# A change to a kernel

A Trainium2 kernel in raw Bass. Each change is traced through the code before it is run; then its result is given, and at the end why.

## The inputs

From the reference program:

~~~python
D_MODEL = 1024
BATCH = 1
SEQ = 512
DEPTH = 2
DEC_BATCH = 8
DEC_SEQ = 4
PAST_LEN = 512
PAGE_SIZE = 128
N_MIXERS = 2
N_ATTN_LAYERS = (DEPTH + 1) // 2
N_REC_LAYERS = DEPTH // 2
N_HEADS = 16
HEAD_DIM = D_MODEL // N_HEADS
KV_GROUPS = 2
HEADS_PER_GROUP = N_HEADS // KV_GROUPS
CMP_BLOCK = 32
CMP_STRIDE = 16
CMP_HIDDEN = 256
SEL_BLOCK = 64
SEL_TOPK = 16
WINDOW = 512
Q_BLOCK = 64
NSA_Q_COLS = N_HEADS * HEAD_DIM
NSA_KV_COLS = 6 * KV_GROUPS * HEAD_DIM
NSA_IN_COLS = NSA_Q_COLS + NSA_KV_COLS + 3 * N_HEADS
ATTN_SCALE = HEAD_DIM ** -0.5
FORCE_SCORE = 1e6
NEG_INF = -1e30
D_RNN = D_MODEL
RG_BLOCKS = 4
RG_BLOCK_DIM = D_RNN // RG_BLOCKS
RG_CONV = 4
RG_C = 8.0
D_FF = 3 * D_MODEL
FFN_CONV = 3
D_PLE = 256
ALPHA = (2 * DEPTH) ** 0.25
BETA = (8 * DEPTH) ** -0.25
LN_EPS = 1e-5
kernel_name = 'nsa_rglru_convffn_hybrid_step'
~~~

The reference program's inputs, by name, type and shape:

~~~text
x_prompt: float32 [1, 512, 1024]
x_sample: float32 [8, 4, 1024]
cache_nsa_kv: float32 [1, 40, 128, 4, 2, 64]
cache_nsa_win: float32 [1, 8, 512, 2, 2, 64]
state_rglru_h: float32 [1, 8, 1024]
state_rglru_conv: float32 [1, 8, 3, 1024]
state_ffn_conv: float32 [2, 8, 2, 6144]
page_table: int32 [8, 4]
p_prompt: float32 [2, 1, 512, 256]
p_sample: float32 [2, 8, 4, 256]
nsa_w_in: float32 [1, 1024, 1840]
nsa_w_out: float32 [1, 1024, 1024]
nsa_cmp_pe: float32 [1, 2, 32, 64]
nsa_cmp_w1: float32 [1, 2, 32, 64, 256]
nsa_cmp_b1: float32 [1, 2, 256]
nsa_cmp_w2: float32 [1, 2, 256, 64]
rg_w_in: float32 [1, 1024, 2048]
rg_conv_w: float32 [1, 4, 1024]
rg_conv_b: float32 [1, 1024]
rg_gate_a_w: float32 [1, 4, 256, 256]
rg_gate_a_b: float32 [1, 1024]
rg_gate_x_w: float32 [1, 4, 256, 256]
rg_gate_x_b: float32 [1, 1024]
rg_lambda: float32 [1, 1024]
rg_w_out: float32 [1, 1024, 1024]
ffn_w_up: float32 [2, 1024, 6144]
ffn_conv_w: float32 [2, 3, 6144]
ffn_conv_b: float32 [2, 6144]
ffn_w_down: float32 [2, 3072, 1024]
ln_mix_g: float32 [2, 1024]
ln_mix_b: float32 [2, 1024]
ln_ffn_g: float32 [2, 1024]
ln_ffn_b: float32 [2, 1024]
ple_w_proj: float32 [2, 256, 1024]
ple_w_gate: float32 [2, 1024, 1024]
~~~

## The kernel

This version passes the check below. Parts that the changes do not touch are left out, as marked.

~~~python
from contextlib import ExitStack
import numpy as np
import concourse.bass as bass
from concourse import mybir
F32 = mybir.dt.float32
F32R = mybir.dt.float32r
BF16 = mybir.dt.bfloat16
I32 = mybir.dt.int32
ALU = mybir.AluOpType
ACT = mybir.ActivationFunctionType
AX_X = mybir.AxisListType.X
P = 128
D = 1024
KT = D // P
SEQ = 512
NB, NS = 8, 4
HALF = 272
HP = 256
TOK = 2 * HALF
DW = HALF + 2
EARLY = 4
HD = 64
NJ = 8
# ... lines 24 to 28 left out
EPS = 1e-5
FT = 24
THIRD = 8
CH = KT * P
OPW = 4624
OPR = OPW // 8
CUT = 288
# ... lines 36 to 48 stand in the diff
        last_user.extend(last)
        for n in range(tiles):
            used_up.append(base_c + sum(1 for u in last if u <= base_t + n))
    one = lambda n: [n]
    section("w_in", 15, lambda n: "act", one)
    section("cmp", 8, lambda n: "dve" if n % 2 else "act", one)
    section("w_out", 8, lambda n: "dve", one)
    for layer in (0, 1):
        if layer == 1:
            section("rec", 8, lambda n: "act", one)
            section("rgate0", 8, lambda n: "act", lambda n: [n // 4])
            section("gbr0", 2, lambda n: "act", one)
# ... lines 61 to 71 stand in the diff
    return TAKER[o], sum(1 for t in TAKER[:o + 1] if t == TAKER[o])
PCOL = {}
_n = 0
for _name, _w in ([(f"{k}{i}", w) for i in (0, 1) for k, w in
                   (("conv", 192), ("ln_mg", 8), ("ln_mb", 8), ("ln_fg", 8), ("ln_fb", 8))]
                  + [("rconv_w", 32), ("rconv_b", 8), ("ga_b", 8), ("gx_b", 8), ("lam", 8), ("cmp_b1", 4),
                     ("pe", 32), ("h0", 64), ("rstate", 192)]):
# ... lines 79 to 85 left out
def build(nc, a, outs):
    ctx = ExitStack()
    with ctx:
        def sb(name, cols, dt=F32, parts=P):
            return ctx.enter_context(nc.sbuf_tensor(name, [parts, cols], dt))
# ... lines 91 to 95 left out
        HI, LO = sb("HI", SLOTS * CH, F32R), sb("LO", SLOTS * CH, F32R)
# ... lines 97 to 101 left out
        X = sb("X", KT * TOK)
# ... lines 103 to 109 left out
        PAGE = sb("PAGE", NB * PAGES, I32, parts=1)
# ... lines 111 to 113 left out
        def over(name, base, col, cols):
            return nc.alloc_sbuf_tensor_at(name, [P, cols], F32R, offset=base + 4 * col)[:, :]
        PS = ctx.enter_context(nc.psum_tensor("PS", [P, 8, 512], F32))
        def carve(at, sizes):
            views = []
            for n in sizes:
                views.append(ARENA[:, at:at + n])
# ... lines 121 to 138 left out
        def shares(name, base, col, kts):
            return over(name, base, col, 2 * kts * 512).rearrange("p (r k q) -> p r k q", r=2, k=kts)
        PTSH = [shares("PTSH0", RING_AT, 4096, 2), shares("PTSH1", RING_AT, 0, 4)]
        PTSL = [shares("PTSL0", RING_AT, 6144, 2), shares("PTSL1", X_AT, 0, 4)]
        CACHE1 = [nc.alloc_sbuf_tensor_at(name, [P, 4096], F32, offset=base)[:, :]
                  for name, base in (("SEL1", GH_AT), ("WIN1", GL_AT))]
# ... lines 145 to 152 left out
        (PP, SQ, RS, LT, PRAW), at_ln = carve(0, [KT * TOK, 2 * TOK, TOK, 2 * TOK, 2 * TOK])
        (EXT, CV, G1, PR, ST, CS), _ = carve(at_ln, [4 * U, 4 * U, U, TOK, 48 * 16, 48 * 18])
        (MP, XS2, DELTA), _ = carve(16160, [TOK, TOK, TOK])
        SQ8 = [PP[:, k * TOK:(k + 1) * TOK] for k in range(KT)]
        EV = (SQ[:, 0:TOK], SQ[:, TOK:2 * TOK])
        XSUM_ = LT[:, TOK:2 * TOK]
        (REC, RR, VV, REXT, RCV, RTM, LAST), _ = carve(0, [KT * TOK, KT * TOK, KT * TOK, 2 * UR, UR, 2 * TOK, 8 * 36])
        GB = nc.alloc_sbuf_tensor_at("GB", [P, KT * TOK], F32, offset=GL_AT)[:, :]
        def t3(ap, n=KT):
            return ap.rearrange("p (k t) -> p k t", k=n)
        X3, PP3, REC3, RR3, VV3, GB3 = t3(X[:, :]), t3(PP), t3(REC), t3(RR), t3(VV), t3(GB)
        XH3, XL3 = t3(XH[:, 0:KT * TOK]), t3(XL[:, 0:KT * TOK])
        GH3, GL3 = t3(GH[:, 0:KT * TOK]), t3(GL[:, 0:KT * TOK])
        OPERANDS = ((XH, XL, XH3, XL3), (GH, GL, GH3, GL3))
        def with_params(buf):
            return buf[:, 0:KT * 2 * DW].rearrange("p (k h t) -> p k h t", k=KT, h=2)
        def par(name, k=0, n=1):
            return PAR[:, PCOL[name] + k:PCOL[name] + k + n]
        def half(ap, h):
            return ap[:, h * HALF:(h + 1) * HALF]
        def halves(ap):
            return ap.rearrange("p (h t) -> p h t", h=2)
        def cached(op, b, gg):
# ... lines 176 to 182 stand in the diff
        tile_done = sem("tile_done")
        act_took, dve_took = sem("act_took"), sem("dve_took")
        act_chain, dve_chain, pool_chain = sem("act_chain"), sem("dve_chain"), sem("pool_chain")
        phase_end = sem("phase_end")
        x_back = sem("x_back")
        x_landed = [sem(f"x_landed{i}") for i in range(4)]
# ... lines 189 to 193 left out
        mid_hi, mid_lo = sem("mid_hi"), sem("mid_lo")
# ... lines 195 to 211 left out
        delta_ready, x_biased = sem("delta_ready"), sem("x_biased")
# ... lines 213 to 224 left out
        IN_COUNT = {name: 8 * n for n, name in enumerate(("x", "ln1_0", "x1", "ln1_1"))}
        MID_COUNT = {"ffn0": 1, "ln2_0": 25, "rec": 33, "gated": 41, "ffn1": 49, "ln2_1": 73}
# ... lines 227 to 230 left out
        def gate_tile(n):
            return O0["rgate0"] + 2 * n if n < 4 else O0["rgate1"] + 2 * (n - 4)
        def branch_tile(n):
            return O0["gbr0"] + n if n < 2 else O0["gbr1"] + n - 2
# ... lines 235 to 249 left out
        for u in range(64):
            FIRST_BLOCK.append(n_blocks)
# ... lines 252 to 258 left out
        def scores_of(u, r=None):
# ... lines 260 to 264 left out
            return both if r is None else both[:, r, :]
# ... lines 266 to 268 left out
        def heads_of(x, n):
            i, j, gg = group(n)
            c0 = (i // 2) * HALF + P * (i % 2)
            return x[64 * gg:64 * gg + 64, j:j + 4, c0:c0 + P]
        def side_by_side(dst, u, r):
            at = dst[:, :, 0:unit(u)[0] + 1, (u % 4) * P:(u % 4 + 1) * P]
            return at if r is None else at[:, r]
        def block_of(u, r, m):
            w = P * (unit(u)[0] + 1)
            if r is None:
# ... lines 279 to 303 left out
        def wait_taken(eng, o, t=None):
            who, n = taken(o)
            if t is None:
                eng.wait_ge(act_took if who == "act" else dve_took, n)
            elif who == "act":
                eng.wait_ge(act_took, 16 * t + n)
            else:
                eng.wait_ge(dve_took, 8 * t + n)
        def transposed(n):
            return FIRST_BLOCK[n]
        def dyn(n, t, k):
            return n if t is None else k * t + n
        def at_phase(eng, n):
# ... lines 317 to 321 left out
            elif n == 3:
                eng.wait_ge(tile_done, O0["rec"])
        def split_hi(act, c, t=None):
            s = c % SLOTS
            act.wait_ge(raw_landed[c % RAWS], dyn(16 * (c // RAWS + 1), t, 16 * 24 // RAWS))
            if c >= SLOTS:
                act.wait_ge(tile_done, dyn(LAST_USER[c - SLOTS] + 1, t, 24))
            nc.scalar.activation(HI[:, s * CH:(s + 1) * CH], RAW[:, (c % RAWS) * CH:(c % RAWS + 1) * CH],
                                 ACT.Copy).then_inc(hi_ready, 1)
        def split_lo(dve, c, t=None):
            s = c % SLOTS
            dve.wait_ge(hi_ready, dyn(c + 1, t, 24))
            nc.vector.tensor_tensor(LO[:, s * CH:(s + 1) * CH], RAW[:, (c % RAWS) * CH:(c % RAWS + 1) * CH],
                                    HI[:, s * CH:(s + 1) * CH].bitcast(F32), ALU.subtract).then_inc(lo_ready, 1)
# ... lines 336 to 343 stand in the diff
                    self.c += 1
        block = ctx.enter_context(nc.Block())
        @block.sync
        def _(sp):
            W = a["w_stream"]
            def load(c, slot):
                sp.dma_start(RAW[:, slot * CH:(slot + 1) * CH], W[c * P:(c + 1) * P, :]).then_inc(raw_landed[slot], 16)
            load(0, 0)
            for i in range(4):
                cols = slice(2 * i * TOK, 2 * (i + 1) * TOK)
                sp.dma_start(X[:, cols], a["x"][:, cols]).then_inc(x_landed[i], 16)
# ... lines 355 to 360 left out
            r0 = C0["w_out"] // RAWS
            with sp.Fori(1, r0) as r:
                stream(r)
            for c in range(r0 * RAWS, (r0 + 1) * RAWS):
                sp.wait_ge(lo_ready, c + 1 - RAWS)
                if c == C0["w_out"]:
# ... lines 367 to 376 left out
        def _(pool):
# ... lines 378 to 393 left out
            chain.did(g.affine_select(out=IDENT[:, :], in_=IDENT[:, :], compare_op=ALU.not_equal, fill=1.0, base=0,
# ... lines 395 to 398 left out
            chain.did(g.affine_select(out=before, in_=before, compare_op=ALU.is_ge, fill=NEG, base=0,
                                      pattern=[[-1, P]], channel_multiplier=1))
            cm = CMASK[:, :].rearrange("p (i c) -> p i c", i=4)
            chain.did(g.affine_select(out=cm, in_=cm, compare_op=ALU.is_ge, fill=NEG, base=-31,
                                      pattern=[[P, 4], [-16, 32]], channel_multiplier=1))
            chain.did(g.affine_select(out=SMALL[:, 0:1], in_=SMALL[:, 0:1], compare_op=ALU.is_ge, fill=0.0, base=-31,
# ... lines 405 to 423 left out
            pool.dma_start(outs["ks"], KS).then_inc(out_dma, 16)
            pool.wait_ge(act_took, 7)
            gsc = a["gate_scratch"]
            with nc.allow_non_contiguous_dma(reason="48 gates per sampled token, 4 bytes each"):
                for h in range(2):
                    for bs in range(4 * NS):
                        rows = gsc[h].rearrange("(b j s) r -> b s j r", b=4, j=NJ)[bs // NS, bs % NS]
                        pool.dma_start(rows, GTC[0:48, h * HALF + HP + bs:h * HALF + HP + bs + 1]).then_inc(gate_dma, 16)
# ... lines 432 to 509 left out
        def _(act):
# ... lines 511 to 538 left out
            for n in range(15):
                act.wait_ge(tile_done, n + 1)
# ... lines 541 to 574 left out
            def q_hi(at):
                for j in range(at, at + 4, 2):
                    for gg in range(2):
                        rows = slice(64 * gg, 64 * gg + 64)
                        s.activation(QS2[gg][rows, j:j + 2, :], QF[rows, j:j + 2, :], ACT.Copy).then_inc(q_split, 1)
            for n in range(8):
# ... lines 581 to 583 left out
                if n % 2 == 0:
                    act.wait_ge(tile_done, o + 1)
# ... lines 586 to 607 left out
                if n == 4:
# ... lines 609 to 611 left out
                    act.wait_ge(lo_ready, C0["w_out"])
# ... lines 613 to 714 left out
            splits.cap = N_CHUNKS
            splits.after(O0["w_out"] - 1)
# ... lines 717 to 720 left out
            def centred(idx, o0, layer=None):
                def part(k):
# ... lines 723 to 726 left out
                    if layer is not None:
                        s.activation(with_params(OPERANDS[1 - layer][0])[:, k, :, 0:HALF], halves(X3[:, k, :]), ACT.Copy,
                                     scale=par(f"ln_mg{layer}", k)).then_inc(dg_hi, 1)
                    s.activation(SQ8[k], X3[:, k, :], ACT.Square).then_inc(sq_ready, 1)
                for k in range(KT):
                    if k == 7:
                        part(7)
                    act.wait_ge(tile_done, o0 + k + 1)
                    splits.after(o0 + k)
                    if k == 2:
                        act.wait_ge(shift_done, idx + 1)
                        s.activation(halves(MP), PS[:, 4:6, 0:HALF], ACT.Copy, scale=4.0).then_inc(shift_took, 1)
                    for m in {2: (0, 1), 3: (2, 3), 4: (4,), 5: (5,), 6: (6,)}.get(k, ()):
                        part(m)
            def delta(idx):
                act.wait_ge(mean_done, idx + 1)
                s.activation(halves(DELTA), PS[:, 4:6, 0:HALF], ACT.Copy).then_inc(delta_ready, 1)
                s.activation(halves(XSUM_), PS[:, 4:6, 0:HALF], ACT.Square).then_inc(delta_ready, 1)
            centred(0, O0["w_out"], 0)
# ... lines 746 to 751 left out
            def tail(layer):
# ... lines 753 to 755 left out
                _, _, bh3, _ = OPERANDS[1 - layer]
                base = O0[f"ffn{layer}"]
                nb = 48 * layer
                def tap_source(m):
                    n, o = m % 16, base + 24 * (m // 16) + m % 16
                    e = EXT[:, (n % 4) * U:(n % 4 + 1) * U]
                    es = e[:, 2 + SEQ:U].rearrange("p (h b c) -> p h b c", h=2, b=4)
                    act.wait_ge(tile_done, o + 1)
# ... lines 764 to 771 left out
                    s.activation(es[:, :, :, 2:6], src[:, :, HP:HALF].rearrange("p h (b s) -> p h b s", b=4),
                                 ACT.Identity, bias=bias).then_inc(act_took, 1)
                def gelu_and_product(p):
# ... lines 775 to 778 left out
                    s.activation(bh3[:, p % 8, :], PR, ACT.Copy).then_inc(mid_hi, 1)
# ... lines 780 to 782 left out
                splits.after(base)
# ... lines 784 to 786 left out
                splits.after(base + 1)
# ... lines 788 to 791 left out
                splits.after(base + 2)
                tap_source(3)
                splits.after(base + 3)
                for t in range(3):
                    for n in range(16):
# ... lines 797 to 799 left out
                        splits.after(base + 24 * t + n)
# ... lines 801 to 808 left out
                    if t < 2:
                        for n in range(8):
                            act.wait_ge(tile_done, base + 24 * t + 16 + n + 1)
                            splits.after(base + 24 * t + 16 + n)
                chain.n += 48
                act.wait_ge(p_landed, 16 * (layer + 1))
                s.activation(ah[:, 0:2 * TOK], PRAW, ACT.Copy).then_inc(ph_ready, 1)
                idx = 2 * layer + 1
                centred(idx, base + 64)
                def proj(k):
                    o = O0[f"proj{layer}"] + k
# ... lines 820 to 826 stand in the diff
                root(idx)
                for k in range(2, 6):
                    proj(k)
                hi = lambda k: normal_hi(idx, k, bh3, mid_hi, par(f"ln_fb{layer}", k))
                hi(0)
                proj(6)
                hi(1)
                proj(7)
                for k in range(2, KT):
                    hi(k)
                for k in range(KT):
                    o = O0[f"gate{layer}"] + k
                    act.wait_ge(tile_done, o + 1)
# ... lines 840 to 853 left out
            for n in range(8):
                o = O0["rec"] + n
                act.wait_ge(tile_done, o + 1)
# ... lines 857 to 863 left out
                s.activation(es[:, :, :, 3:7], banks(o)[:, :, HP:HALF].rearrange("p h (b s) -> p h b s", b=4),
# ... lines 865 to 869 left out
            def gate_values(n):
                o = gate_tile(n)
                act.wait_ge(tile_done, o + 1)
                s.activation(halves(RR3[:, n, :]), banks(o), ACT.Sigmoid, bias=par("ga_b", n)).then_inc(act_took, 1)
                splits.after(o)
                act.wait_ge(tile_done, o + 2)
# ... lines 876 to 889 left out
            def branch_copy(n):
                o = branch_tile(n)
                act.wait_ge(tile_done, o + 1)
# ... lines 893 to 898 left out
            def branch(n):
                o = branch_tile(n)
                act.wait_ge(tile_done, o + 1)
# ... lines 902 to 932 left out
            centred(2, O0["rg_out"], 1)
            tail(1)
        @block.vector
        def _(dve):
# ... lines 937 to 960 left out
            def cmp_lo_prompt(kv, hi, dst, piece):
                dve.wait_ge(cs_hi, piece + 1)
                view = lambda t: t[:, :].rearrange("p (m c) -> p m c", m=8)[:, :, 512:OPR]
                for gg in range(2):
                    cols = slice(gg * 32, gg * 32 + 32)
# ... lines 966 to 971 left out
            for n in range(15):
                dve.wait_ge(tile_done, n + 1)
# ... lines 974 to 985 left out
            def q_lo(at):
                for j in range(at, at + 4, 2):
                    for gg in range(2):
                        dve.wait_ge(q_split, j + gg + 1)
                        rows, other = slice(64 * gg, 64 * gg + 64), slice(64 - 64 * gg, 128 - 64 * gg)
# ... lines 991 to 1005 left out
            for n in range(8):
# ... lines 1007 to 1009 left out
                if n % 2:
                    dve.wait_ge(tile_done, o + 1)
# ... lines 1012 to 1014 left out
                    rows = lambda ap: ap.rearrange("p (r c) -> p r c", c=32)
# ... lines 1016 to 1031 left out
                if n == 3:
                    q_lo(0)
                    dve.wait_ge(w2_took, 1)
                    for gg in range(2):
                        rows = slice(64 * gg, 64 * gg + 64)
                        for x in range(2):
                            v.tensor_tensor(KCD[64 * x:64 * x + 64, 1, gg, :], PS[rows, 5, 0:32],
                                            KCD[rows, 0, gg, :].bitcast(F32), ALU.subtract).then_inc(qk_lo, 1)
# ... lines 1040 to 1047 left out
                if n == 5:
                    dve.wait_ge(qk_hi, 4)
                    for gg in range(2):
                        rows = slice(64 * gg, 64 * gg + 64)
# ... lines 1052 to 1088 left out
            def cmp_lo_part(c):
                m = CMP_BLOCK_AT[c]
                dve.wait_ge(pt_act, m + 1)
                for jq in range(2):
                    cols = slice(256 * jq, 256 * jq + 256)
# ... lines 1094 to 1208 left out
            def residual(o, k, scale):
                dve.wait_ge(tile_done, o + 1)
# ... lines 1211 to 1221 left out
            def centred(idx, o0, scale, layer=None):
# ... lines 1223 to 1241 left out
                def lo(k):
                    if layer is not None:
                        hi, lo = (with_params(t)[:, k, :, 0:HALF] for t in OPERANDS[1 - layer][0:2])
                        dve.wait_ge(dg_hi, KT * layer + k + 1)
                        v.scalar_tensor_tensor(out=lo, in0=halves(X3[:, k, :]), scalar=par(f"ln_mg{layer}", k),
                                               in1=hi.bitcast(F32), op0=ALU.mult, op1=ALU.subtract).then_inc(dg_lo, 1)
                def pair(p):
                    dve.wait_ge(sq_ready, 8 * idx + 2 * p + 2)
                    v.tensor_tensor(SQ8[2 * p], SQ8[2 * p], SQ8[2 * p + 1], ALU.add).then_inc(pair_ready, 1)
                beside = {1: ((residual_sum, 1),),
                          2: ((centre, 0), (centre, 1), (centre, 2), (ahead, 3), (total, 1)),
                          3: ((ahead, 4), (total, 2), (total, 3), (lo, 0), (pair, 0)),
                          4: ((ahead, 5), (total, 4), (lo, 1), (lo, 2)),
                          5: ((ahead, 6), (total, 5), (lo, 3), (pair, 1), (lo, 4)),
                          6: ((ahead, 7), (total, 6), (lo, 5), (pair, 2), (lo, 6))}
                for k in range(KT):
                    if k < FUSED:
                        residual(o0 + k, k, scale)
                    else:
                        dve.wait_ge(tile_done, o0 + k + 1)
# ... lines 1262 to 1271 left out
                pair(3)
                splits.after(o0 + 7)
            def centre_again(idx, ks):
                dve.wait_ge(delta_ready, 2 * idx + 1)
                dve.wait_ge(sq_ready, 8 * idx + 8)
                for k in ks:
                    chain.did(v.tensor_tensor(X3[:, k, :], X3[:, k, :], DELTA, ALU.subtract))
            def variance(idx):
                dve.wait_ge(delta_ready, 2 * idx + 2)
                dve.wait_ge(var_done, 4 * idx + 4)
                v.scalar_tensor_tensor(out=halves(LT[:, 0:TOK]), in0=PS[:, 6:8, 0:HALF], scalar=EPS, in1=halves(XSUM_),
# ... lines 1283 to 1342 left out
            def tail(layer):
                _, _, ah3, al3 = OPERANDS[layer]
                ah, al = OPERANDS[layer][0:2]
                _, _, bh3, bl3 = OPERANDS[1 - layer]
                base = O0[f"ffn{layer}"]
                nb = 48 * layer
                for e in range(4):
                    v.memset(EXT[:, e * U:e * U + 2], 0.0).then_inc(ext_free, 1)
                for e in range(2):
                    v.memset(SMALL[:, 4 + e:5 + e], 0.0).then_inc(prod_done, 1)
                if layer == 0:
                    v.memset(SMALL[:, 7:8], 0.0).then_inc(mid_lo, 1)
                def early(n):
                    o = base + n
                    b = 2 * (o % 2)
                    nc_, bw = SMALL[:, 400 + 2 * n:401 + 2 * n], SMALL[:, 401 + 2 * n:402 + 2 * n]
                    ev = EV[n % 2]
                    dve.wait_ge(tile_done, o + 1)
                    if n >= 2:
                        dve.wait_ge(act_took, taken(o - 2)[1])
                    chain.did(v.tensor_scalar(nc_, PS[:, b, HALF:HALF + 1], -1.0, None, ALU.mult))
                    chain.did(v.tensor_copy(bw, PS[:, b, HALF + 1:DW]))
                    chain.sync()
                    chain.did(v.scalar_tensor_tensor(out=halves(ev), in0=halves(DELTA), scalar=nc_, in1=PS[:, b:b + 2, 0:HALF],
# ... lines 1367 to 1377 left out
                splits.after(base)
# ... lines 1379 to 1388 left out
                splits.after(base + 1)
# ... lines 1390 to 1392 left out
                splits.after(base + 2)
                splits.after(base + 3)
# ... lines 1395 to 1404 left out
                def product(p):
# ... lines 1406 to 1409 left out
                    dve.wait_ge(mid_lo, MID_COUNT[f"ffn{layer}"] + p)
                    chain.did(v.tensor_tensor(halves(PR)[:, :, 0:HP], G1[:, 0:SEQ].rearrange("p (h t) -> p h t", h=2),
                                              cv[:, 0:SEQ].rearrange("p (h t) -> p h t", h=2), ALU.mult))
                    v.tensor_tensor(halves(PR)[:, :, HP:HALF].rearrange("p h (b s) -> p h b s", b=4),
                                    seqs(G1), seqs(CV[:, (n % 4) * U:(n % 4 + 1) * U]), ALU.mult).then_inc(prod_done, 1)
                    dve.wait_ge(mid_hi, MID_COUNT[f"ffn{layer}"] + p + 1)
                    dve.wait_ge(prod_done, PROD0[layer] + p + 1)
                    sub_lo(bl3[:, p % 8, :], PR, bh3[:, p % 8, :], mid_lo)
                for t in range(3):
                    for n in range(16):
                        taps(16 * t + n)
                        if t or n >= EARLY:
                            splits.after(base + 24 * t + n)
                        if n % 2 == 1:
                            product(8 * t + n // 2)
                    if t < 2:
                        for n in range(8):
                            dve.wait_ge(x_biased, KT * layer + n + 1)
                            residual(base + 24 * t + 16 + n, n, 1.0 if t else ALPHA)
                            splits.after(base + 24 * t + 16 + n)
# ... lines 1430 to 1432 left out
                centred(idx, base + 64, 1.0)
                for k in range(2):
                    splits.after(O0[f"proj{layer}"] + k)
                centre_again(idx, range(0, 2))
                variance(idx)
                centre_again(idx, range(2, 4))
                inverse_root(idx)
                lo = lambda k: lo_part(k, bh3, bl3, mid_hi, MID_COUNT[f"ln2_{layer}"], mid_lo, idx, par(f"ln_fb{layer}", k))
# ... lines 1441 to 1452 stand in the diff
                chain.sync()
                scaled(4)
                scaled(5)
                centre_again(idx, range(6, 8))
                lo(4)
                chain.sync()
# ... lines 1459 to 1461 left out
                for k in (6, 7):
                    splits.after(O0[f"proj{layer}"] + k)
                lo(6)
                lo(7)
                for k in range(KT):
                    o = O0[f"gate{layer}"] + k
# ... lines 1468 to 1482 left out
            centred(0, O0["w_out"], ALPHA, 0)
# ... lines 1484 to 1494 left out
            rg0 = MID_COUNT["rec"]
            for n in range(8):
                o = O0["rec"] + n
# ... lines 1498 to 1514 left out
                for h in range(2):
                    rows = RCV[:, SEQ + 3 + 28 * h:SEQ + 31 + 28 * h].rearrange("p (b c) -> p b c", b=4)[:, :, 0:4]
                    ins = v.scalar_tensor_tensor(out=r3[:, h, HP:HALF].rearrange("p (b s) -> p b s", b=4),
                                                 in0=es[:, 4 * h:4 * h + 4, 3:7], scalar=w(3),
                                                 in1=rows, op0=ALU.mult, op1=ALU.add)
# ... lines 1520 to 1527 left out
                sub_lo(GL3[:, n, :], REC3[:, n, :], GH3[:, n, :], mid_lo)
            dve.wait_ge(mid_lo, rg0 + 8)
# ... lines 1530 to 1541 left out
            def scan(n):
# ... lines 1543 to 1548 left out
                v.tensor_tensor_scan(REC3[:, n, HALF:HALF + HP], RR3[:, n, HALF:HALF + HP], VV3[:, n, HALF:HALF + HP],
                                     REC3[:, n, HP - 1:HP], ALU.mult, ALU.add).then_inc(h_ready, 1)
            l3 = LAST.rearrange("p (k c) -> p k c", k=8)
            def sample_steps(g):
                ks = slice(4 * g, 4 * g + 4)
                smp = lambda t: (t.rearrange("p (k t) -> p k t", k=16)[:, 8 * g:8 * g + 8, HP:HALF]
# ... lines 1555 to 1565 left out
                chain.did(v.tensor_copy(l3[:, ks, 27:28], REC3[:, ks, HALF + HP - 1:HALF + HP]))
                return v.tensor_copy(l3[:, ks, 28:36].rearrange("p k (h b) -> p k h b", h=2),
# ... lines 1568 to 1574 left out
            def gated_lo(n):
                dve.wait_ge(mid_hi, MID_COUNT["gated"] + n + 1)
                dve.wait_ge(prod_done, GATED0 + n + 1)
                sub_lo(GL3[:, n, :], REC3[:, n, :], GH3[:, n, :], mid_lo)
# ... lines 1579 to 1611 left out
            dve.wait_ge(tile_done, branch_tile(7) + 1)
            param_columns(1)
            centred(2, O0["rg_out"], ALPHA, 1)
            tail(1)
        @block.tensor
        def _(pe):
            mm, tr = nc.tensor.matmul, nc.tensor.transpose
            def wt(ring, c, k):
                at = (c % SLOTS) * CH + k * P
# ... lines 1621 to 1641 stand in the diff
            def cmp_scores(c):
                i = CMP_BLOCKS[c]
                for j in range(NJ):
                    for gg in range(2):
                        for x in range(2):
                            ins = mm(PS[:, 6 + c % 2, 64 * j + 32 * gg:64 * j + 32 * gg + 32],
                                     QS2[gg][:, j, i * P:(i + 1) * P], KCD[:, x, gg, :], start=x == 0, stop=x == 1)
                ins.then_inc(sc_done, 1)
            for n in range(8):
                o, c = O0["cmp"] + n, C0["cmp"] + n
# ... lines 1652 to 1655 left out
                chunk_ready(c)
                wait_taken(pe, o - 2)
                for m in range(8):
                    for w, parts in ((wt(HI, c, m), (h_, l_)), (wt(LO, c, m), (h_,))):
                        for x in parts:
                            first, last = m == 0 and x is h_ and len(parts) == 2, m == 7 and len(parts) == 1
                            mm(PS[:, b, 0:CUT], w, x[:, m * OPR:m * OPR + CUT], start=first, stop=last)
                            ins = mm(PS[:, b + 1, 0:OPR - CUT], w, x[:, m * OPR + CUT:(m + 1) * OPR],
                                     start=first, stop=last)
                ins.then_inc(tile_done, 1)
                if n == 3:
                    pe.wait_ge(hid_ready, 2)
                    pe.wait_ge(w2_landed, 16)
                    for gg in range(2):
                        for hh in range(2):
                            mm(PS[64 * gg:64 * gg + 64, 4, 0:256], W2[:, hh * 64:hh * 64 + 64],
                               HS[:, hh * 512 + gg * 256:hh * 512 + gg * 256 + 256], start=hh == 0, stop=hh == 1)
                    for gg in range(2):
                        for hh in range(2):
                            ins = mm(PS[64 * gg:64 * gg + 64, 5, 0:32], W2[:, hh * 64:hh * 64 + 64],
# ... lines 1676 to 1678 left out
                    for i in range(4):
                        c0 = (i // 2) * HALF + P * (i % 2)
                        tr(PS[:, 5, 64 + 48 * i:112 + 48 * i], GTC[0:48, c0:c0 + P], IDENT[0:48, 0:48])
# ... lines 1682 to 1686 left out
                if n == 4:
                    pe.wait_ge(w2_took, 1)
                    pe.wait_ge(qk_lo, 8)
                    for row, tl in ((32, 3), (64, 5)):
                        for b in range(NB):
                            ins = mm(PS[row:row + 4, 4 + b // 4, (b % 4) * P:(b % 4 + 1) * P],
# ... lines 1693 to 1700 left out
            def compressed():
                pe.wait_ge(hid_ready, 4)
                pe.wait_ge(tr_took, 2)
                for b in range(NB):
                    for gg in range(2):
                        for hh in range(2):
                            mm(PS[0:32, 1 + 2 * (b // 4), (b % 4) * P + gg * HD:(b % 4) * P + gg * HD + HD],
                               HS[:, hh * 512 + gg * 256 + b * 32:hh * 512 + gg * 256 + b * 32 + 32],
                               W2[:, 128 + hh * 64:128 + hh * 64 + 64], start=hh == 0, stop=hh == 1)
                for r in range(4):
                    for gg in range(2):
                        for hh in range(2):
                            ins = mm(PS[32 * r:32 * r + 32, 5, gg * HD:gg * HD + HD],
# ... lines 1714 to 1717 left out
            def scores(u):
# ... lines 1719 to 1724 left out
                for r in (slice(0, 2),) if narrow(u) else (0, 1):
                    k4 = lambda t: t[:, gg, :].rearrange("p (r k) -> p r k", r=2)[:, r, 0:w]
                    mask = DMASK[:, :].unsqueeze(1).to_broadcast([P, 2, P]) if narrow(u) else DMASK[:, :]
                    mm(at[:, r, :], q, k4(KKH), start=True, stop=False)
                    mm(at[:, r, :], q, k4(KKL), start=False, stop=False)
                    ins = mm(at[:, r, w - P:w], DIAG[:, :], mask, start=False, stop=True)
                ins.then_inc(s_done, 1)
            def trans(u, r, m):
                for x, rr in enumerate((0, 1) if r is None else (r,)):
# ... lines 1734 to 1786 left out
            def other_scores(x):
                hb, gg = x // 2, x % 2
                rows = slice(64 * gg, 64 * gg + 64)
# ... lines 1790 to 1810 left out
            def sample_values(x):
# ... lines 1812 to 1819 left out
                for r in range(3):
                    for out, cols in seqs:
                        ins = mm(cached_sums(x)[out, r, :], ptm[0:96, r, out], VM[0:96, cols], start=True, stop=r == 0)
                    if r:
                        for n in range(PAGES):
                            for bb, (out, cols) in enumerate(seqs):
                                ins = mm(cached_sums(x)[out, r, :], PT2[x % 2][:, r - 1, n * P + 32 * bb:n * P + 32 * bb + 32],
# ... lines 1827 to 1834 left out
            wait_taken(pe, O0["cmp"] + 7)
            scores(0)
            scores(1)
            for u in range(64):
# ... lines 1839 to 1843 left out
                for m, r in blocks_of(u):
                    pe.wait_ge(ps_ready, 2 * u + 2 if r is None else 2 * u + r + 1)
# ... lines 1846 to 1880 left out
            def stat(bank, src, first, last):
                for h in range(2):
                    ins = mm(PS[:, bank + h, 0:HALF], ONES[:, :], src[:, h * HALF:(h + 1) * HALF], start=first, stop=last)
# ... lines 1884 to 1900 left out
            def beside_first(layer, k):
                pe.wait_ge(dg_lo, KT * layer + k + 1)
# ... lines 1903 to 1906 left out
            for n in range(8):
                tile(O0["w_out"] + n, C0["w_out"] + n, range(KT), XH3, XL3, 0)
                beside(0, n)
            def tail(layer):
                ah, al, ah3, al3 = OPERANDS[layer]
                bh, bl, bh3, bl3 = OPERANDS[1 - layer]
                base, c0 = O0[f"ffn{layer}"], C0[f"ffn{layer}"]
                in0, mid0 = IN_COUNT[f"ln1_{layer}"], MID_COUNT[f"ffn{layer}"]
                pe.wait_ge(gb_ready, 2 * layer + 2)
                for t in range(3):
                    for n in range(16):
                        m = 24 * t + n
                        if m < EARLY:
                            tile(base + m, c0 + m, range(KT), with_params(bh), with_params(bl), 0, width=DW,
                                 each=(lambda k: beside_first(layer, k)) if n == 0 else None)
# ... lines 1922 to 1931 stand in the diff
                ph3, pl3 = (t[:, 0:2 * TOK].rearrange("p (k t) -> p k t", k=2) for t in (ah, al))
                def proj(lo, hi):
                    pe.wait_ge(pl_ready, layer + 1)
                    for n in range(lo, hi):
                        tile(po + n, pc + n // 4, (2 * (n % 4), 2 * (n % 4) + 1), ph3, pl3, 0)
                proj(0, 1)
                mean(2 * layer + 1)
# ... lines 1939 to 1947 stand in the diff
                     each=(lambda k: pe.wait_ge(in_lo, IN_COUNT["x1"] + k + 1)) if n == 0 else None)
            def gates(n):
                pe.wait_ge(mid_lo, MID_COUNT["rec"] + 2 * (n // 2) + 2)
                c = C0["rgate0"] + n // 2 if n < 4 else C0["rgate1"] + n // 2 - 2
                for gate in range(2):
                    w = 4 * (n % 2) + 2 * gate
                    tile(gate_tile(n) + gate, c, (w, w + 1), GH3, GL3, 2 * (n // 2))
            for n in range(4):
                gates(n)
            for n in range(2):
                tile(branch_tile(n), C0["gbr0"] + n, range(KT), XH3, XL3, 0)
            for n in range(4, 8):
                gates(n)
            for n in range(2, 8):
                tile(branch_tile(n), C0["gbr1"] + n - 2, range(KT), XH3, XL3, 0)
            for n in range(8):
                tile(O0["rg_out"] + n, C0["rg_out"] + n, range(KT), GH3, GL3, 0,
                     each=(lambda k: pe.wait_ge(mid_lo, MID_COUNT["gated"] + k + 1)) if n == 0 else None)
# ... lines 1966 to 1976 left out
def lay_out(x):
# ... lines 1978 to 1983 left out
    gate = win[:, D + 6 * P:].reshape(D, 2, NJ, 3).transpose(0, 2, 1, 3).reshape(D, 48)
    w_in = np.concatenate([win[:, kv0:kv0 + 6 * P], gate, np.zeros((D, P - 48), f), q], axis=1)
    w1 = z["nsa_cmp_w1"][0].reshape(2, 2, 8, 2, HD, 2, P).transpose(0, 5, 1, 3, 4, 2, 6).reshape(8, P, CH)
    w_out = z["nsa_w_out"][0].reshape(16, HD, D)[heads].reshape(D, D)
    parts = [chunks(w_in), w1, chunks(w_out)]
    def ffn(i):
        up = chunks(z["ffn_w_up"][i])
        out = []
        for t in range(3):
            for p in range(8):
                out += [up[8 * t + p][None], up[24 + 8 * t + p][None]]
            out.append(chunks(z["ffn_w_down"][i][D * t:D * (t + 1)]))
        proj = z["ple_w_proj"][i].reshape(256, 8, P).transpose(1, 0, 2)
        return out + [pair_chunks(proj), chunks(z["ple_w_gate"][i])]
# ... lines 1998 to 2002 left out
    parts += ffn(0) + [rin[8:], gates[:2], rin[:2], gates[2:], rin[2:8], chunks(z["rg_w_out"][0])] + ffn(1)
    stream = np.concatenate(parts, axis=0)
    assert stream.shape == (N_CHUNKS, P, CH), (stream.shape, N_CHUNKS)
    col = lambda v: v.reshape(-1, P).T
    cols = []
    for i in (0, 1):
        taps = np.concatenate([z["ffn_conv_w"][i], z["ffn_conv_b"][i][None]], axis=0)
        cols += [channels(taps.T), col(z["ln_mix_g"][i]), col(z["ln_mix_b"][i]),
                 col(z["ln_ffn_g"][i]), col(z["ln_ffn_b"][i])]
    pe = z["nsa_cmp_pe"][0].reshape(2, 2, 8, 2, HD).transpose(3, 4, 0, 2, 1).reshape(P, 32)
    cols += [col(z["rg_conv_w"][0].reshape(-1)), col(z["rg_conv_b"][0]), col(z["rg_gate_a_b"][0]), col(z["rg_gate_x_b"][0]),
             col(z["rg_lambda"][0]), col(z["nsa_cmp_b1"][0].reshape(-1)), pe,
             channels(z["state_rglru_h"][0].T), channels(z["state_rglru_conv"][0].transpose(2, 0, 1).reshape(D, 24))]
    params = np.ascontiguousarray(np.concatenate(cols, axis=1))
# ... lines 2017 to 2042 left out
OUTPUTS = {"y": (P, KT * TOK), "kcmp": (P, 1024), "kt4": (P, 4 * SEQ), "ks": (P, 192), "win_old": (NB * 127, 1024),
           "rg": (P, 8 * 36), "ffn_conv": (2, P, 48 * 18)}
def kernel(**inputs):
# ... lines 2046 to 2056 left out
    y = o["y"].reshape(P, KT, 2, HALF).transpose(2, 3, 1, 0).reshape(2, HALF, D)
# ... lines 2058 to 2061 left out
    ks = o["ks"].reshape(2, HD, 6, 32).transpose(3, 2, 0, 1)
# ... lines 2063 to 2073 left out
~~~

## The check

Each version is built for the chip and then run in the instruction-level simulator with its race detector on. The run must end, and the outputs must be finite and agree with the reference within bounds. A version can fail by a data race, a semaphore race, a deadlock, NaN or inf, wrong values, a read of memory that it has not written, or a refusal by the build. The simulator fills memory that was never written with NaN and refuses most reads of bytes that still belong to an earlier tile.

## Change 1, to the kernel above

~~~diff
--- before.py
+++ after.py
@@ -36,13 +36,14 @@
 IN_TILES = ["kcmp", "vcmp", "ksel", "vsel", "kwin", "vwin", "gate"] + ["q"] * 8
 def plan():
     first_chunk, first_tile = {}, {}
-    taker, last_user, used_up = [], [], []
-    def section(name, tiles, takers, chunks_of):
+    taker, last_user, used_up, pair = [], [], [], []
+    def section(name, tiles, takers, chunks_of, pair_of=None):
         first_chunk[name], first_tile[name] = len(last_user), len(taker)
         n_chunks = 1 + max(max(chunks_of(n)) for n in range(tiles))
         base_t, base_c = len(taker), len(last_user)
         last = [0] * n_chunks
         for n in range(tiles):
+            pair.append(pair_of(n) if pair_of else len(taker) % 2)
             taker.append(takers(n))
             for c in chunks_of(n):
                 last[c] = base_t + n
@@ -61,11 +62,12 @@
             section("rgate1", 8, lambda n: "act", lambda n: [n // 4])
             section("gbr1", 6, lambda n: "act", one)
             section("rg_out", 8, lambda n: "dve", one)
-        section(f"ffn{layer}", 72, lambda n: "act" if n % 24 < 16 else "dve", one)
-        section(f"proj{layer}", 8, lambda n: "act", lambda n: [n // 4])
-        section(f"gate{layer}", 8, lambda n: "act", one)
-    return first_chunk, first_tile, taker, last_user, used_up
-C0, O0, TAKER, LAST_USER, USED_UP = plan()
+        section(f"ffn{layer}", 72, lambda n: "act" if n % 24 < 16 else "dve", one, lambda n: n % 2)
+        section(f"proj{layer}", 8, lambda n: "act", lambda n: [n // 4], lambda n: n % 2)
+        section(f"gate{layer}", 8, lambda n: "act", one, lambda n: (0, 1, 2, 0, 1, 0, 1, 0)[n])
+    pair_before = [max((x for x in range(o) if pair[x] == pair[o]), default=None) for o in range(len(pair))]
+    return first_chunk, first_tile, taker, last_user, used_up, pair, pair_before
+C0, O0, TAKER, LAST_USER, USED_UP, PAIR, PAIR_BEFORE = plan()
 N_CHUNKS = len(LAST_USER)
 RAWS, SLOTS, AHEAD = 2, 4, 3
 def taken(o):
@@ -176,7 +178,7 @@
             at = op[:, :].rearrange("p (m c) -> p m c", m=8)[:, :, gg * 256 + 32 * b:gg * 256 + 32 * b + 32]
             return at.rearrange("p m (n c) -> p n m c", n=PAGES)
         def banks(o):
-            b = 2 * (o % 2)
+            b = 2 * PAIR[o]
             return PS[:, b:b + 2, 0:HALF]
         raw_landed = [sem(f"raw_landed{i}") for i in range(RAWS)]
         hi_ready, lo_ready = sem("hi_ready"), sem("lo_ready")
@@ -336,8 +338,8 @@
         class Splits:
             def __init__(self, eng, fn):
                 self.eng, self.fn, self.c, self.cap = eng, fn, 0, N_CHUNKS
-            def after(self, o, t=None):
-                upto = min((USED_UP[o] if o >= 0 else 0) + AHEAD, self.cap)
+            def after(self, o, t=None, more=0):
+                upto = min((USED_UP[o] if o >= 0 else 0) + AHEAD + more, self.cap)
                 while self.c < upto:
                     if self.c < N_CHUNKS:
                         self.fn(self.eng, self.c, t)
@@ -820,7 +822,7 @@
                     act.wait_ge(tile_done, o + 1)
                     act.wait_ge(var_done, 4 * idx + k // 2 + 1)
                     s.activation(halves(PP3[:, k, :]), banks(o), ACT.Copy).then_inc(act_took, 1)
-                    splits.after(o)
+                    splits.after(o, more=1 if k == 3 else 0)
                 proj(0)
                 delta(idx)
                 proj(1)
@@ -1441,12 +1443,12 @@
                 scaled = lambda k: normal(idx, k, par(f"ln_fg{layer}", k))
                 scaled(0)
                 scaled(1)
+                splits.after(O0[f"proj{layer}"] + 3)
                 lo(0)
+                splits.after(O0[f"proj{layer}"] + 3, more=1)
                 scaled(2)
                 lo(1)
                 scaled(3)
-                for k in range(2, 6):
-                    splits.after(O0[f"proj{layer}"] + k)
                 lo(2)
                 centre_again(idx, range(4, 6))
                 lo(3)
@@ -1621,21 +1623,26 @@
                 return ring[:, at:at + P]
             def chunk_ready(c, t=None):
                 pe.wait_ge(lo_ready, dyn(c + 1, t, 24))
+            def ready(o, c, t=None):
+                chunk_ready(c, t)
+                if PAIR_BEFORE[o] is not None:
+                    wait_taken(pe, PAIR_BEFORE[o], t)
+            def products(o, c, k, xh, xl, x, first, last, rows=P, width=HALF):
+                cols = lambda t, h: t[:, x, h, :] if width > HALF else t[:, x, h * HALF:(h + 1) * HALF]
+                b = 2 * PAIR[o]
+                for w, parts in ((wt(HI, c, k), (xh, xl)), (wt(LO, c, k), (xh,))):
+                    for n, part in enumerate(parts):
+                        for h in range(2):
+                            ins = mm(PS[0:rows, b + h, 0:width], w[:, 0:rows], cols(part, h),
+                                     start=first and len(parts) == 2 and n == 0, stop=last and len(parts) == 1)
+                if last:
+                    ins.then_inc(tile_done, 1)
             def tile(o, c, ks, xh, xl, x0, rows=P, t=None, each=None, width=HALF):
-                chunk_ready(c, t)
-                wait_taken(pe, o - 2, t) if o >= 2 else None
-                cols = lambda x, k, h: x[:, k, h, :] if width > HALF else x[:, k, h * HALF:(h + 1) * HALF]
-                b = 2 * (o % 2)
+                ready(o, c, t)
                 for n, k in enumerate(ks):
                     if each:
                         each(n)
-                    for w, parts in ((wt(HI, c, k), (xh, xl)), (wt(LO, c, k), (xh,))):
-                        for x in parts:
-                            for h in range(2):
-                                first = n == 0 and w is not None and x is xh and parts[-1] is xl
-                                last = n == len(ks) - 1 and len(parts) == 1
-                                ins = mm(PS[0:rows, b + h, 0:width], w[:, 0:rows], cols(x, x0 + n, h), start=first, stop=last)
-                ins.then_inc(tile_done, 1)
+                    products(o, c, k, xh, xl, x0 + n, n == 0, n == len(ks) - 1, rows, width)
             for n in range(15):
                 tile(n, C0["w_in"] + n, range(KT), XH3, XL3, 0, rows=48 if n == 6 else P,
                      each=(lambda k: pe.wait_ge(in_lo, k + 1)) if n == 0 else None)
@@ -1922,10 +1929,16 @@
                         else:
                             tile(base + m, c0 + m, range(KT), ah3, al3, 0,
                                  each=(lambda k: pe.wait_ge(in_lo, in0 + k + 1)) if m == EARLY else None)
-                    for n in range(8):
+                    m = 24 * t + 16
+                    for n, ks in ((0, range(7)), (1, range(4)), (0, (7,)), (1, range(4, 8))):
+                        if ks[0] == 0:
+                            ready(base + m + n, c0 + m + n)
+                        for k in ks:
+                            pe.wait_ge(mid_lo, 8 * t + mid0 + k + 1)
+                            products(base + m + n, c0 + m + n, k, bh3, bl3, k, k == 0, k == 7)
+                    for n in range(2, 8):
                         m = 24 * t + 16 + n
-                        tile(base + m, c0 + m, range(KT), bh3, bl3, 0,
-                             each=(lambda k: pe.wait_ge(mid_lo, 8 * t + mid0 + k + 1)) if n == 0 else None)
+                        tile(base + m, c0 + m, range(KT), bh3, bl3, 0)
                         if t == 2:
                             beside(2 * layer + 1, n)
                 pc, po = C0[f"proj{layer}"], O0[f"proj{layer}"]
@@ -1939,9 +1952,16 @@
                 proj(1, 2)
                 squares(2 * layer + 1, 3)
                 proj(2, 8)
-                for n in range(8):
-                    tile(O0[f"gate{layer}"] + n, C0[f"gate{layer}"] + n, range(KT), bh3, bl3, 0,
-                         each=(lambda k: pe.wait_ge(mid_lo, MID_COUNT[f"ln2_{layer}"] + k + 1)) if n == 0 else None)
+                go, gc = O0[f"gate{layer}"], C0[f"gate{layer}"]
+                pe.wait_ge(delta_ready, 4 * layer + 4)
+                for k in range(KT):
+                    pe.wait_ge(mid_lo, MID_COUNT[f"ln2_{layer}"] + k + 1)
+                    for n in range(3):
+                        if k == 0:
+                            ready(go + n, gc + n)
+                        products(go + n, gc + n, k, bh3, bl3, k, k == 0, k == 7)
+                for n in range(3, 8):
+                    tile(go + n, gc + n, range(KT), bh3, bl3, 0)
             tail(0)
             for n in range(8):
                 tile(O0["rec"] + n, C0["rec"] + n, range(KT), XH3, XL3, 0,
~~~

### Trace

1. The diff, hunk by hunk.
 - `plan()` gains a `pair` list: `len(taker) % 2` by default, `n % 2` for `ffn` and `proj`, and (0,1,2,0,1,0,1,0) for `gate`. `PAIR_BEFORE[o]` is the previous tile of the same pair.
 - `banks(o)` takes its base bank from `2 * PAIR[o]`.
 - `Splits.after` gains `more`.
 - ACT `proj(3)` splits one chunk further.
 - DVE moves its splits around `lo(0)`.
 - PE's `tile` becomes `ready` plus `products`, with bank `2 * PAIR[o]` and a wait on `PAIR_BEFORE[o]`.
 - Down tiles 0 and 1 of each third are interleaved, and `beside` is left in the loop over 2 to 7.
 - Gate tiles 0 to 2 are interleaved over pairs 0, 1 and 2 (banks 0 to 5), after a `delta_ready` wait.

2. Tile numbers. `w_in` has 15, `cmp` 8 and `w_out` 8, so `O0["ffn0"]` = 31, an odd number. Then `proj0` = 103, `gate0` = 111, `rec` = 119, `rgate0` = 127, `gbr0` = 135, `rgate1` = 137, `gbr1` = 145, `rg_out` = 151 and `ffn1` = 159, odd as well. For tiles 0 to 30, PAIR equals `o % 2`, so nothing moves before ffn0. In ffn0, tile 31 gets PAIR 0, where `o % 2` gave 1; tile 32 gets PAIR 1, where it gave 0. Every ffn tile is thus on the other pair than before, in both layers.

3. Does the changed wait hold PE correctly at the seam? `w_out` tiles 29 and 30 have pairs 1 and 0. Tile 31 (pair 0) has `PAIR_BEFORE` 30 and tile 32 (pair 1) has 29. Tile 33 waits for 31 and tile 34 for 32. The takers of 29 and 30 are DVE, whose takes come in its `centred`, before its tail, so nothing waits in a circle. The pool of banks is consistent for every reader that goes through `banks(o)`.

4. Does every reader go through `banks(o)`? ACT's `proj` and the Sigmoid in `gate_values` do. DVE's `early(n)` does not. It prints `o = base + n` and `b = 2 * (o % 2)`, and no hunk touches it. For layer 0 and n = 0: o = 31, b = 2. It waits `dve.wait_ge(tile_done, o + 1)`, that is 32, then reads `PS[:, b, HALF:HALF + 1]`, `PS[:, b, HALF + 1:DW]` and `PS[:, b:b + 2, 0:HALF]`: banks 2 and 3. PE wrote tile 31 through `b = 2 * PAIR[o]` = 0, into banks 0 and 1, with width DW = 274. So `early(0)` reads the wrong pair.

5. What does PE do to banks 2 and 3 at that time? Tile 32 is `m = 1 < EARLY`, so it has `each=None` and writes banks 2 and 3 over columns 0 to 273. Its gates are `lo_ready` for its chunk and the take of tile 29. Is `lo_ready` for it given only after `early(0)`? There is one chunk per tile up to here, so C0 of ffn0 is 31 and tile 32 uses chunk 32. After tile 30 the call `splits.after(o0 + 7)` at the end of DVE's `centred` reaches USED_UP[30] + 3 = 34, so chunks 31 to 33 are split before the tail starts. That wait is therefore no order with `early(0)`. The take of tile 29 is earlier still, in `residual`.

6. Could another wait order them? `early(0)` waits for `tile_done` 32, which tile 31 gives; tile 32's completion would be 33. In the other direction, PE issues tile 32 straight after tile 31 with the two waits of step 5. Nothing DVE does inside `early(0)` is awaited by tile 32. So DVE's reads of banks 2 and 3 and PE's writes of the same banks on all partitions are unordered both ways. The Trainium skill, on the PSUM page, states that a TensorE write and a VectorE read in one bank and quadrant at once are a collision the hardware does not arbitrate.

7. The next trip confirms it. `early(1)`: o = 32, b = 0, after `tile_done` 33. PE's tile 33 (pair 0) writes banks 0 and 1 after the take of tile 31 by ACT, with no wait on `early(1)`. Whatever the race gives, `early(0)` would also take its two `SMALL` columns and its `ev` from a bank that does not hold tile 31. Values would be wrong too, but the race is met at the same reads. Layer 1, base 159, repeats it.

8. Other places, briefly. The `more=1` split at proj 3 reaches USED_UP + 4. The last chunk then reuses a slot whose user, proj 3, has finished, so SLOTS = 4 is enough for gate chunk 2. Both engines reach that count before gate tile 2 needs it.

9. `delta_ready` has two increments per index, so at index 2·layer+1 it reaches 4·layer+4, which matches the wait. It puts bank 4 and 5 writes of gate tile 2 after both ACT reads of `PS[:, 4:6]` in `delta`. Pair 2's predecessor is None in layer 0, and `ready` skips that.

10. Interleaved tiles finish in order: tile 0 ends with k = 7 before tile 1 gets k = 4 to 7, and gate tiles end 0, 1, 2 at k = 7. So `tile_done` still counts tiles in order. Tiles in different pairs use different banks, so one start flag does not clear another's bits.

11. `beside(2 * layer + 1, n)` is no longer called for n = 0 and 1. Its body is left out, so what those two calls would do is not decided here.

12. Weighing. The splits, the gate wait and the interleaving close on printed lines. The unchanged `b = 2 * (o % 2)` in `early`, against odd bases 31 and 159, does not close. It is met at the first ffn tile, on any schedule, as an unordered DVE read against PE writes in banks 2 and 3. Wrong values would follow behind it. The forecast is a data race.

Verdict before the run: it fails with a data race (chance of passing: 3 in 100).

### Result

The version failed with a data race.

~~~text
PsumBankConflict: PSUM bank conflict (core 0): DVE READ(PS) and the earlier PE WRITE(PS) both use PSUM bank 2, partitions 0-31, and nothing orders them: the earlier instruction is PE instruction #3049 and engine DVE is only synchronized with PE instructions through #3022.
Prior Instruction I-11665 :  PE Matmult out=[dt.float32@PS_set+1024:[[4096, 128], [1, 274]]] in=[dt.float32r@GL_set+2192:[[4624, 128], [1, 274]], dt.float32r@HI_set+512:[[4096, 128], [1, 128]]] start_tensor_calc=False stop_tensor_calc=False tile_size=(128, 128) tile_position=(0, 0) 
Current Instruction I-5891 : DVE TensorScalarPtr wait:S[tile_done]>=32 out=[dt.float32@SMALL_set+400:[[512, 128], [1, 1]]] in=[dt.float32@PS_set+1296:[[4096, 128], [1, 1]], -1] op0=AluOpType.mult reverse0=False op1=AluOpType.bypass reverse1=False apply_transpose=False is_tensor_scalar_addr=False is_scalar_tensor_tensor=False is_tensor_tensor_scan=False negate_second_output=False  update:S[dve_chain]++1
~~~

## Trying a fix

Steps 4 to 6 found this: `early(0)` waits `tile_done` >= 32 and reads at PS+1296, which is 1024 + HALF, in bank 2, while PE's write at PS+1024 belongs to tile 32. `early` must take its base from `PAIR[o]`; no other printed reader keeps the parity.

~~~diff
--- before.py
+++ after.py
@@ -1357,5 +1357,5 @@
                 def early(n):
                     o = base + n
-                    b = 2 * (o % 2)
+                    b = 2 * PAIR[o]
                     nc_, bw = SMALL[:, 400 + 2 * n:401 + 2 * n], SMALL[:, 401 + 2 * n:402 + 2 * n]
                     ev = EV[n % 2]
~~~

`early` now reads tile 31 from banks 0 and 1 and tile 32 from banks 2 and 3, after their `tile_done` counts, in both layers alike. The patch adds no wait and no memory. The remaining risk lies behind the first fault: a left-out reader that still uses tile parity, the dropped `beside` calls for 0 and 1, or the gate tiles on banks 4 and 5. The printed counts close, so a pass is likely. Chance of passing: 88 in 100.

The patched version passed the check.

The run confirms that reading the pair from `PAIR[o]` clears the conflict in both layers, and that no second fault stood behind it in the simulator; the patched version was not run on a chip. The patch cures the fault: `early` reads the tile it waited for. It adds no wait and gives up no part of the change. The splits, the interleaving and the dropped `beside` calls passed together, none of them tested alone.

## Why change 1 failed

The deciding rule is the message's bank conflict: two engines on one PSUM bank and the same partitions need an order between them. The PSUM page of the Trainium skill agrees: the hardware does not arbitrate such a pair. Before change 1 both sides used `o % 2`, and that agreement protected the line. A chip is harmed too (not run), and `early(0)` would read the wrong tile's banks even without a collision.

The trace in hindsight. The forecast was right, by the real cause. Step 4 decided it, and steps 5 and 6 gave the missing order. Their chunk count holds: 31 + 3 = 34, so chunks 31 to 33 are split early.

Step 7's wrong-value remark was not run. ACT's and DVE's takes in steps 3 and 7 rest partly on left-out lines, and step 11 left `beside` undecided. Step 5 places the take of tile 29 in `residual`, which the printed code does not show: tile 29 is k = 6, `residual` is called there only for `k < FUSED`, and the value of `FUSED` is left out. The take still belongs to `centred`, so the argument holds. The patched version keeps the interleaving, the splits and the gate order, so those doubts are settled for the simulator only.

To carry over. When a change moves the choice of PSUM bank from a tile number's parity to a table, search every engine for readers and writers that still compute the bank themselves, and check them at tiles where the table and the parity differ, as at the odd section bases here.
